# A change to a kernel

A Trainium2 kernel in Tile. Each change is traced through the code before it is run; then its result is given, and at the end why.

## The inputs

From the reference program:

~~~python
D_MODEL = 1024
BATCH = 1
SEQ = 512
DEPTH = 1
ROPE_THETA = 500000.0
EPS = 1e-6
Q_BLOCK = 128
NEG = -1e30
MLA_HEADS = 8
MLA_NOPE = 64
MLA_ROPE = 32
MLA_QK = MLA_NOPE + MLA_ROPE
MLA_V = 64
MLA_Q_LORA = 768
MLA_KV_LORA = 256
NSA_HEADS = 8
NSA_KV_GROUPS = 2
NSA_REP = NSA_HEADS // NSA_KV_GROUPS
NSA_HEAD = 64
NSA_ROT = NSA_HEAD // 4
CMP_LEN = 32
CMP_STRIDE = 16
CMP_HIDDEN = 256
SEL_LEN = 64
SEL_TOP = 8
SEL_Q_BLOCK = 64
WINDOW = 256
N_NSA_BRANCH = 3
FORCE_BONUS = 1e4
KV_W = NSA_KV_GROUPS * NSA_HEAD
N_BRANCH = 2
D_FF = -(-8 * D_MODEL // (3 * 256)) * 256
N_MOD = 6
IN_SIZES = (MLA_Q_LORA, MLA_KV_LORA, MLA_ROPE, NSA_HEADS * NSA_HEAD,
            KV_W, KV_W, KV_W, KV_W, KV_W, KV_W,
            NSA_HEADS * N_NSA_BRANCH, D_MODEL, D_MODEL)
D_IN = sum(IN_SIZES)
DEPTH_2 = 2
HEAD_DIM = 64
N_HEADS = D_MODEL // HEAD_DIM
N_HEADS_A = N_HEADS // 4
N_HEADS_B = N_HEADS // 4
N_HEADS_C = N_HEADS - N_HEADS_A - N_HEADS_B
WIDTH_A = N_HEADS_A * HEAD_DIM
def setup_inputs(seed=0):
    out = dict(first_inputs(seed))
    for name, value in second_inputs(seed + 1).items():
        if name != "x":
            out[name + "_2"] = value
    return out
def setup_inputs(seed=0):
    import zlib
    import numpy as np
    out = dict(_drawn_inputs(seed))
    spreads = {}
    factors = {'norm1_gain': 8.0,
     'mla_q_a_gain': 8.0,
     'mla_kv_a_gain': 8.0,
     'mla_q_gain': 8.0,
     'mla_k_gain': 8.0,
     'nsa_q_gain': 8.0,
     'nsa_kc_gain': 8.0,
     'nsa_ks_gain': 8.0,
     'nsa_kw_gain': 8.0,
     'cmp_pos_k': 8.0,
     'cmp_w1_k': 3.048,
     'cmp_w2_k': 3.172,
     'cmp_pos_v': 4.097,
     'norm2_gain': 7.092,
     'g_mix_2': 2.992,
     'lambda_k1_2': 4.108,
     'lambda_q2_2': 2.84,
     'g_diff_2': 42.848,
     'g_ffn_2': 7.945,
     'conv_b_2': 15.498,
     'g_final_2': 22.924}
    for name, (base, spread) in spreads.items():
        noise = np.random.default_rng([zlib.crc32(name.encode()), seed]).standard_normal(out[name].shape)
        drawn = base * np.exp(spread * noise) if base else spread * noise
        out[name] = __import__('jax').numpy.asarray(drawn.astype(out[name].dtype))
    for name, factor in factors.items():
        out[name] = (out[name] * factor).astype(out[name].dtype)
    return out
~~~

## The kernel

This version passes the check below. Parts that the changes do not touch are left out, as marked.

~~~python
import math
from contextlib import ExitStack
import concourse.bass as bass
import concourse.tile as tile
from concourse import mybir
from concourse._compat import with_exitstack
F32 = mybir.dt.float32
F32R = mybir.dt.float32r
I32 = mybir.dt.int32
AF = mybir.ActivationFunctionType
OP = mybir.AluOpType
AX = mybir.AxisListType
PSUM = bass.MemoryType.PSUM
S = 512
D = 1024
KD = D // 128
NB = S // 128
# ... lines 18 to 21 left out
INV = [
# ... lines 23 to 30 left out
C2 = 0.03125
C3 = math.floor((TWO_PI - C1 - C2) * 2.0 ** 20) / 2.0 ** 20
C4 = TWO_PI - C1 - C2 - C3
# ... lines 34 to 62 stand in the diff
RB = (0.24, 0.1, 0.1)
AT1 = (0, 6, 6, 6)
NA = (20, 25)
# ... lines 66 to 68 left out
WOUT = ("C", "AB")
@with_exitstack
def blocks_kernel(ctx: ExitStack, tc: tile.TileContext, A, out):
    nc = tc.nc
    V, SC, G, PE = nc.vector, nc.scalar, nc.gpsimd, nc.tensor
    cp = ctx.enter_context(tc.tile_pool(name="const", bufs=1))
    rp = ctx.enter_context(tc.tile_pool(name="raw", bufs=RAWS))
    wp = ctx.enter_context(tc.tile_pool(name="wsp", bufs=4))
    up = ctx.enter_context(tc.tile_pool(name="u", bufs=US))
    sp = ctx.enter_context(tc.tile_pool(name="small", bufs=12))
    pp = ctx.enter_context(tc.tile_pool(name="psum", bufs=2, space=PSUM))
    def U(shape=(128, 512), dt=F32, name="u"):
        return up.tile(list(shape), dt, name=name, tag="u")
    def SM(shape, name="sm"):
        w = 1
        for d in shape[1:]:
            w *= d
        if w <= 48:
            return sp.tile(list(shape), F32, name=name, tag="sm", bufs=16)
        return sp.tile(list(shape), F32, name=name, tag="sl", bufs=4)
    def PS(tag, shape=(128, 512), bufs=2):
        return pp.tile(list(shape), F32, name="ps_" + tag, tag=tag, bufs=bufs)
    def PD(shape=(128, 512)):
        return PS("d", shape, 2)
    def mm(o, l, r, start, stop):
        PE.matmul(o, lhsT=l, rhs=r, start=start, stop=stop)
    def tr(o, i):
        n = i.shape[0]
        PE.transpose(o, i, ident[:n, :n])
# ... lines 98 to 100 left out
    def f32(ap):
        return ap.bitcast(F32)
    def flat(t):
        return t.rearrange("p a b -> p (a b)")
    def raw_load(src, r0, nk, c0, n):
        t = rp.tile([128, nk, n], F32, name="raw", tag="raw")
        nc.sync.dma_start(
            out=t, in_=src[r0:r0 + 128 * nk, c0:c0 + n].rearrange("(k p) n -> p k n", p=128)
        )
        return t
# ... lines 111 to 114 left out
    def split(raw, eng=None, ins=None):
        if eng is None:
            eng = {"V": V, "G": G}[turn["pattern"][turn["i"] % len(turn["pattern"])]]
            turn["i"] += 1
        hi = wp.tile(list(raw.shape), F32R, name="whi", tag="whi")
        lo = wp.tile(list(raw.shape), F32R, name="wlo", tag="wlo")
        with ExitStack() as after:
            for i in gate:
                after.enter_context(tc.issue_after(i))
            a = SC.copy(hi, raw)
            b = eng.tensor_tensor(lo, raw, f32(hi), op=OP.subtract)
        if ins is not None:
            ins[:] = [a, b]
        return hi, lo
    def fm_weights(src, nk, c0, ncols, r0=0):
        for c in range(c0, c0 + ncols, 256):
            n = min(256, c0 + ncols - c)
            step = 1024 // n
            tiles = [[] for _ in range(n // 128)]
            for k0 in range(0, nk, step):
                k = min(step, nk - k0)
                hi, lo = split(raw_load(src, r0 + 128 * k0, k, c, n))
                for i in range(k):
                    for q in range(n // 128):
                        cs = slice(128 * q, 128 * q + 128)
# ... lines 140 to 142 left out
    def fm_start(parts, nk, X, nh=1):
        ps = [[PS(t, bufs=n) for t, n in (("d", 2), ("s", 3))] for _ in parts]
        ws = {}
# ... lines 146 to 162 left out
    def fm_product(src, nk, c0, ncols, X, evac, r0=0, m0=0):
        for m, tiles in fm_weights(src, nk, c0 + 128 * m0, ncols - 128 * m0, r0):
            m += m0
            ps = PD()
            n = len(tiles)
            for j, (k, hi, lo) in enumerate(tiles):
                xh, xl = X[k]
                mm(ps, hi, xh, j == 0, False)
                mm(ps, hi, xl, False, False)
                mm(ps, lo, xh, False, j == n - 1)
                yield 0.64
            evac(m, ps)
    def fm_halves(src, nk, c0, X, evac, r0=0):
        ws = [t for _, t in fm_weights(src, nk, c0, 256, r0)]
# ... lines 177 to 187 left out
    def tm_product(src, nk, cols, X, evac):
        n = sum(w for _, w in cols)
        step = min(nk, 1024 // n)
        parts = []
        def load(k0):
            k = min(step, nk - k0)
            raw = rp.tile([128, k, n], F32, name="raw", tag="raw")
            o = 0
            for c0, w in cols:
                nc.sync.dma_start(
                    out=raw[:, :, o:o + w],
                    in_=src[128 * k0:128 * (k0 + k), c0:c0 + w].rearrange("(k p) n -> p k n", p=128),
                )
                o += w
            parts.append(split(raw))
        for b in range(NB):
            ps = PD((128, n))
            for k in range(nk):
                xh, xl = X[k]
                xh, xl = xh[:, 128 * b:128 * b + 128], xl[:, 128 * b:128 * b + 128]
                while len(parts) * step < min(nk, k + AHEAD * step):
                    load(len(parts) * step)
                hi, lo = (t[:, k % step] for t in parts[k // step])
                mm(ps, xh, hi, k == 0, False)
                mm(ps, xh, lo, False, False)
                mm(ps, xl, hi, False, k == nk - 1)
                yield 0.00125 * n
            evac(b, ps)
    def run(*gens):
        for g in gens:
            for _ in g:
                pass
    def chain(*gens):
        for g in gens:
            yield from g
# ... lines 223 to 239 left out
    def after(gen, n, key):
        for i, c in enumerate(gen):
            if i == n:
                yield from mark(key)
            yield c
# ... lines 245 to 247 left out
    def merge(main, filler, ratio, finish=True):
# ... lines 249 to 251 left out
        def step():
# ... lines 253 to 281 left out
    def split_act(src_ap, shape=(128, 512), scale=None, name="x"):
        hi = U(shape, F32R, name + "h")
        lo = U(shape, F32R, name + "l")
# ... lines 285 to 289 left out
            last["lo"] = V.scalar_tensor_tensor(lo, src_ap, scale, f32(hi), op0=OP.mult, op1=OP.subtract)
# ... lines 291 to 293 left out
    G.affine_select(out=ident, in_=ident, pattern=[[-1, 128]], compare_op=OP.is_equal, fill=0.0,
                    base=0, channel_multiplier=1)
    ones = cp.tile([128, 1], F32, name="ones")
    V.memset(ones, 1.0)
    hsel = cp.tile([128, 2], F32, name="hsel")
# ... lines 299 to 301 left out
    mhalf = cp.tile([128, 64], F32, name="mhalf")
    V.memset(mhalf, -0.5)
    start = ExitStack()
    start.enter_context(tc.manual_schedule())
    ji = U((128, 512), I32, "ji")
# ... lines 307 to 342 stand in the diff
    V.tensor_scalar(maskC, jf, 0.0, BIG, op0=OP.is_gt, op1=OP.mult)
# ... lines 344 to 358 stand in the diff
        for d in dst.shape[1:]:
            w *= d
        m = mhalf[:, :w]
        if len(dst.shape) == 3:
            m = m.rearrange("p (a b) -> p a b", b=dst.shape[2])
        return G.tensor_tensor(dst, dst, m[:dst.shape[0]], op=OP.pow)
    cT = cp.tile([128, 8], F32, name="cT")
    c_in = vcols("c", 0, 8)
    SC.activation(cT, c_in, AF.Exp, scale=-1.0)
# ... lines 368 to 543 stand in the diff
        a = U((128, 9, 16), F32, "ang")
        V.tensor_tensor(a, posf[:, :, None].to_broadcast([128, 9, 16]),
                        invt[:, None, :].to_broadcast([128, 9, 16]), op=OP.mult)
# ... lines 547 to 552 left out
        q = U((128, 9, 16), F32, "angq")
        V.tensor_scalar(q, a, math.pi / 2, None, op0=OP.add)
        V.tensor_scalar(k, q, PI_F, -TWO_PI, op0=OP.is_gt, op1=OP.mult)
# ... lines 556 to 635 stand in the diff
    dump("h", H[0][0].bitcast(F32))
    late = ExitStack()
    for eng in ENDS:
        late.enter_context(tc.issue_after(eng))
# ... lines 640 to 642 left out
    def ev_cq(m, ps):
        a = sqa[0] if m < 6 else sqa[1]
        if m in (0, 6):
            SC.activation(a, ps, AF.Square)
        else:
            t = U(name="sq")
            SC.activation(t, ps, AF.Square)
            G.tensor_tensor(a, a, t, op=OP.add)
        CQ.append(split_act(ps, scale=vcol("q_a", m) if m < 6 else vcol("kv_a", m - 6), name="cq"))
    for m, ps in enumerate(d1p):
        ev_cq(m, ps)
    ENDS.append(last["lo"].ins)
    late.close()
    groups = adas(AG[0])
    run(blend(fm_product(w_in, KD, 768, 256, H, lambda m, ps: ev_cq(6 + m, ps)), groups, RB[0], False))
    gate.clear()
# ... lines 659 to 670 stand in the diff
        s = cp.tile([128, nb, 2, half], F32, name="s" + name)
        cv = cos[:, b0:b0 + nb, :].rearrange("p b (h s) -> p b h s", s=st)[:, :, :, 0]
        sv = sin[:, b0:b0 + nb, :].rearrange("p b (h s) -> p b h s", s=st)[:, :, :, 0]
        V.tensor_copy(c[:, :, 0], cv)
        V.tensor_copy(c[:, :, 1], cv)
# ... lines 676 to 699 left out
    def rope(eng, v, tab, b, half, n, p=128):
# ... lines 701 to 713 left out
        eng.tensor_tensor(a, x, cb, op=OP.mult)
        eng.tensor_tensor(r[:, :, 0:half], x[:, :, half:2 * half], s0, op=OP.mult)
        eng.tensor_tensor(r[:, :, half:2 * half], x[:, :, 0:half], s1, op=OP.mult)
        eng.tensor_tensor(x, a, r, op=OP.add)
    maskK = cp.tile([128, 4, 32], F32, name="maskK")
    V.tensor_copy(maskK, ki)
    V.tensor_scalar(maskK, maskK, 0.0, BIG, op0=OP.is_gt, op1=OP.mult)
# ... lines 721 to 728 left out
    V.tensor_reduce(ls, lt, axis=AX.X, op=OP.add)
    SC.activation(ls, ls, AF.Exp)
    V.tensor_tensor(lam, ls[:, 0], ls[:, 1], op=OP.subtract)
# ... lines 732 to 737 left out
    for a, n in zip(sqa, (768, 256)):
        ps = PS("t", (128, 4))
        for b in range(NB):
            mm(ps[:, b:b + 1], a[:, 128 * b:128 * b + 128], ones, True, True)
        r = cp.tile([128, 4], F32, name="rsa%d" % n)
# ... lines 743 to 749 stand in the diff
    gts = cp.tile([128, 4, 24], F32, name="gts")
    def vsplit(dst, src, scale=None):
        hi, lo = dst[:, :, 0:64], dst[:, :, 64:128]
        if scale is None:
            SC.copy(hi, src)
            V.tensor_tensor(lo, src, f32(hi), op=OP.subtract)
        else:
            SC.activation(hi, src, AF.Copy, scale=scale)
            V.scalar_tensor_tensor(lo, src, scale, f32(hi), op0=OP.mult, op1=OP.subtract)
    def ev0(b, ps):
        NQ.append(U((128, 8, 64), F32, "nq"))
        SC.copy(kpe[:, b], ps[:, 0:32])
# ... lines 762 to 774 stand in the diff
        SC.copy(NK[b][:, 2:4], ps[:, 128:256].rearrange("p (h d) -> p h d", d=64))
        vsplit(VSW[b][:, 2:4], ps[:, 256:384].rearrange("p (h d) -> p h d", d=64))
        SC.activation(gts[:, b], ps[:, 384:408], AF.Exp, scale=-1.0)
    def to_fm(src, w, o=0):
        ps = PS("t")
        for b in range(NB):
            tr(ps[:w, 128 * b:128 * b + 128], src[b][:, o:o + w])
        return ps[:w]
    def key0(kind, q):
        return max(0, q - 2) if kind == "win" else 0
    def scores(passes, mask, scale, kind, res, gate=None, tok=None):
        mn = SM((128, 4))
        den = SM((128, 4))
        r = SM((128, 4))
# ... lines 789 to 795 left out
        def qk(q):
            if q >= 2:
                tiles[q] = PS("s", bufs=3)
            k0 = key0(kind, q)
# ... lines 800 to 804 left out
        def softmax(q):
# ... lines 806 to 810 left out
            SC.activation(P[q], P[q], AF.Exp, scale=-1.0 if tok is None else tok[1][:, q:q + 1],
                          bias=mn[:, q:q + 1], accum_out=den[:, q:q + 1])
# ... lines 813 to 831 left out
                {"V": V, "G": G}[NORM[q]].tensor_scalar(P[q], P[q], r[:, q:q + 1], None, op0=OP.mult)
    def apply_v(P, kind, po, vf, start, stop):
        spans = [(kb, kb, min(NB, kb + 3) if kind == "win" else NB) for kb in range(NB)]
        groups = [[spans[0]], [spans[1], spans[3]], [spans[2]]]
        pend = []
        for gi, gr in enumerate(groups):
# ... lines 838 to 846 left out
            if o <= 256:
                both = U((128, 2, o), F32R, "pt")
                hi, lo = both[:, 0], both[:, 1]
            else:
                hi = U((128, o), F32R, "pth")
                lo = U((128, o), F32R, "ptl")
# ... lines 853 to 859 left out
        for i, (q0, w, hi, lo, kb) in enumerate(pend):
# ... lines 861 to 898 left out
    V.tensor_tensor(kps, kpe, kpe, op=OP.mult)
    V.tensor_reduce(ssp, kps, axis=AX.X, op=OP.add)
# ... lines 901 to 910 left out
    def mla_q(hg):
# ... lines 912 to 922 left out
    def mla_k(hg):
# ... lines 924 to 943 left out
    def mla_unit(hg, h, pair, ratio):
# ... lines 945 to 953 left out
        def first():
            rate[0] = ratio
            qh, ql = st.pop("q")
            kh, kl = st.pop("k")
            st["P"] = []
            yield from scores([(qh, kh), (qh, kl), (ql, kh)], maskC, 1.0, "full", st["P"],
                              tok=(rq[hg][:, :, h], rqn[hg][:, :, h]))
            normalise(*st["P"][0])
# ... lines 962 to 967 left out
    run(mla_k(0), mla_q(0))
    rsq = [SM((128, 2, 8)) for _ in range(2)]
    def nsa_prep():
        rsk = SM((128, 4, 4))
        for b in range(NB):
            t = U((128, 4, 64), F32, "sq")
            SC.activation(t, NK[b], AF.Square)
            V.tensor_reduce(rsk[:, b], t, axis=AX.X, op=OP.add)
            yield 0.4
        rsqrt_cols(rsk, rsk, 64)
        V.tensor_scalar(gts, gts, 1.0, None, op0=OP.add)
        V.reciprocal(gts, gts)
        yield 3.0
        for b in range(NB):
# ... lines 982 to 988 stand in the diff
                t = U((128, 8, 64), F32, "sq")
                SC.activation(t, NQ[2 * i + j], AF.Square)
                V.tensor_reduce(rsq[i][:, j], t, axis=AX.X, op=OP.add)
# ... lines 992 to 1002 stand in the diff
            G.tensor_tensor(NQ[b], NQ[b], rsq[b // 2][:, b % 2, :, None].to_broadcast([128, 8, 64]), op=OP.mult)
            rope(G, NQ[b], T16q, b, 8, 8)
# ... lines 1005 to 1021 stand in the diff
                for lp in range(2):
                    G.tensor_tensor(T[64 * lp:64 * lp + 64, :, g],
                                    cv[64 * g:64 * g + 64, :, jh:jh + 31, lp],
                                    pv_[64 * g:64 * g + 64, jh, :, lp, None].to_broadcast([64, 8, 31]),
                                    op=OP.add)
                yield 0.5
            CT[i].append(split_act(T, (128, 8, 2, 31), name="T"))
            yield 0.5
    CH = []
    def cmp_hidden(i):
        w1 = A[("cmp_w1_k", "cmp_w1_v")[i]][0]
        ph = PD((128, 256))
        for jh, (th, tl) in enumerate(CT[i]):
            for q in range(2):
                wh, wl = split(raw_load(w1, 1024 * jh + 512 * q, 4, 0, 256))
# ... lines 1037 to 1049 left out
        SC.dma_start(out=t, in_=w.rearrange("(k p) n -> p k n", p=128))
# ... lines 1051 to 1053 left out
        for _ in range(2):
# ... lines 1055 to 1058 left out
    def cmp_end():
        cmp_tiles()
        w2k, w2v = (load_w2(A[n][0]) for n in ("cmp_w2_k", "cmp_w2_v"))
        def turn(t):
            p2 = PS("t", (128, 2, 62))
# ... lines 1064 to 1066 left out
        p2 = turn(CH[0])
        h1 = SM((128, 2, 62))
        SC.activation(h1, p2, AF.Copy, scale=0.5)
        yield 1.0
        p2 = turn(CH[1])
# ... lines 1072 to 1110 left out
        res = []
        for src, name in ((kh, "ka"), (kl, "kl")):
# ... lines 1113 to 1127 left out
    def stack_q(src, o, scale=None):
# ... lines 1129 to 1146 left out
    def nsa_units(g):
# ... lines 1148 to 1191 left out
        def unit(r_, br, hd):
# ... lines 1193 to 1195 left out
            def first():
                rate[0] = RU[4 * g + r_]
                qa = heads[r_]
                ka, kl = (KS_, KW_)[br - 1][g]
                st["P"] = []
                yield from scores([(qa, ka), (qa, kl)], (maskC, maskW)[br - 1], SC8, kind,
                                  st["P"], gv[:, :, h, br])
                normalise(*st["P"][0])
# ... lines 1204 to 1224 left out
    def gate_product(i, m0=0, n=KD):
# ... lines 1226 to 1229 left out
        yield from fm_product(w_in, KD, (2360, 3384)[i], 128 * n, H, ev, m0=m0)
    M1 = [None] * KD
    def y_product(i, wo, O):
# ... lines 1233 to 1238 left out
        if i == 0:
            yield from fm_product(wo, 4, 0, 1024, O, ev)
        else:
            yield from fm_start([(wo, 0, 0, ev), (wo, 256, 0, lambda m, ps: ev(m + 2, ps))], 4, O)
# ... lines 1243 to 1265 stand in the diff
                blend(gate_product(0, 0, GH), chain(nsa_prep(), nsa_keys(), mark("nsa")), 1.0),
                cmp_hidden(0), cmp_hidden(1), blend(gate_product(0, GH), chain(cmp_end(), mark("cmp")), RC),
                blend(chain(need("om4"), y_product(0, A["w_o_mla"][0], OM), gate_product(1)),
                      adas(AG[1]), RB[1]), load_x()), rate)
    run(y_product(1, A["w_o_nsa"][0], ON))
    gth = cp.tile([128, 8], F32, name="gth")
    V.tensor_scalar(gth, mod[:, 16:24], 0.5, None, op0=OP.mult)
    def sq_acc(acc, m, src, th=slice(0, S)):
        if m == 0:
            acc += [U(name="acc"), U(name="sql")]
        t = acc[0] if m == 0 else acc[1] if m == KD - 1 else U(name="sq")
        SC.activation(t[:, th], src, AF.Square)
        if 0 < m < KD - 1:
            G.tensor_tensor(acc[0][:, th], acc[0][:, th], t[:, th], op=OP.add)
    def rstd_half(acc, h, r):
        ps = PS("o", (128, 2), 1)
# ... lines 1282 to 1288 left out
        ps = PS("t", (128, 4))
# ... lines 1290 to 1299 left out
        ps = PS("t")
# ... lines 1301 to 1309 left out
    acc = []
    def ev_out(m, ps, th=slice(0, S)):
# ... lines 1312 to 1316 left out
        fm_product(wo, KD, 0, 768, M1, ev_out, m0=4))
    g2 = cp.tile([128, 8], F32, name="g2")
    V.scalar_tensor_tensor(g2, mod[:, 32:40], 1.0, vcols("norm2_gain", 0, 8),
                           op0=OP.add, op1=OP.mult)
    H = []
    def norm2(h, acc):
# ... lines 1323 to 1328 left out
        for k in range(KD):
            if h == 0:
                H.append((U(dt=F32R, name="hh"), U(dt=F32R, name="hl")))
            hi, lo = (t[:, th] for t in H[k])
# ... lines 1333 to 1344 left out
        G.iota(ji, pattern=[[1, 512]], base=-384, channel_multiplier=-1)
# ... lines 1346 to 1355 left out
        V.tensor_scalar(mt, mf, 0.0, BIG, op0=OP.is_equal, op1=OP.mult)
        V.tensor_tensor(maskD, maskC, mt, op=OP.add)
# ... lines 1358 to 1360 left out
    NH = 2
    lo_engine(LO[1])
    HF = KF // NH
    acc1, acc = acc, []
    XS = []
# ... lines 1366 to 1376 left out
    for part in range(NH):
# ... lines 1378 to 1405 left out
    for l in range(2):
# ... lines 1407 to 1411 left out
        H = XS
# ... lines 1413 to 1417 left out
        QUADS = {
# ... lines 1419 to 1460 left out
            V.scalar_tensor_tensor(of, of, vcol("g_diff", l), pb, op0=OP.mult, op1=OP.mult)
# ... lines 1462 to 1485 left out
            def first():
                rate[0] = R2["A"]
                ops = st.pop("ops")
                st["P"] = []
                for c in range(2):
                    yield from scores([ops[c]], maskC, 1.0, "full", st["P"])
                (P0, r0), (P1, r1) = st["P"]
                V.tensor_scalar(r1, r1, lam[:, l:l + 1], None, op0=OP.mult)
                normalise(P0, r0, ND)
                for q in range(NB):
                    V.scalar_tensor_tensor(P0[q], P1[q], r1[:, q:q + 1], P0[q], op0=OP.mult, op1=OP.add)
# ... lines 1497 to 1517 left out
            def first():
                rate[0] = ratio
                stk = pair["q"][hh]
                ka, kl = pair["k"][hh]
                st["P"] = []
                yield from scores([(stk, ka), (stk, kl)], mask, SC8, "full", st["P"])
                normalise(*st["P"][0])
# ... lines 1525 to 1564 left out
        acc = []
        XS = [None] * KD
# ... lines 1567 to 1570 left out
        ks = sorted(QUADS[nm][7] + pr for nm in ORDER if nm not in "".join(WOUT) for pr in range(2))
# ... lines 1572 to 1581 left out
        rows = scale_rows(acc)
        H = XS
        acc = []
        XS = []
        lo_engine(LO[3])
        def conv(ps, j):
# ... lines 1588 to 1595 left out
        for part in range(NH):
# ... lines 1597 to 1629 left out
            cols = 768 if part == NH - 1 and l == 1 else 1024
            run(fm_product(A["w_down_2"][l], HF, 0, cols, F, upd, r0=128 * HF * part))
        dump("xin%d" % (l + 1), X[0])
    def final(h):
        r = SM((128, 2))
        yield from rstd_half(acc, h, r)
        for b in range(2):
            o = 256 * h + 128 * b
            for i in range(2):
                ps = PD() if h and not b else PS("t")
                for k in range(4):
                    tr(ps[:, 128 * k:128 * k + 128], X[4 * i + k][:, o:o + 128])
                t = U(name="outt")
                if i == 0:
                    SC.activation(t, ps, AF.Copy, scale=r[:, b:b + 1])
                else:
                    V.tensor_scalar(t, ps, r[:, b:b + 1], None, op0=OP.mult)
                nc.sync.dma_start(out=out[0, o:o + 128, 512 * i:512 * i + 512], in_=t)
# ... lines 1648 to 1668 stand in the diff
    with tile.TileContext(nc) as tc:
        blocks_kernel(tc, aps, out)
    r = run_bass_kernel_spmd(nc, [arrays], core_ids=[0])
    return r.results[0]["out_0"]
~~~

## The check

Each version is built for the chip and then run in the instruction-level simulator with its race detector on. The run must end, and the outputs must be finite and agree with the reference within bounds. A version can fail by a data race, a semaphore race, a deadlock, NaN or inf, wrong values, a read of memory that it has not written, or a refusal by the build. The simulator fills memory that was never written with NaN and refuses most reads of bytes that still belong to an earlier tile. Tile gives a tile its slot at its first write; tiles of one tag take their slots in the order in which the code first writes them, while other ready work may be reordered; a deadlock over slots is found when the kernel is built. The race detector takes semaphore waits and drains, with what follows from them, as order. Queue order serves between TensorE's matmuls and transposes, except in the row-tile case below; on another engine it does not order a compute instruction's write after an earlier compute instruction's read, whatever the distance. It also counts as data races, when nothing orders them, two engines on one PSUM bank and 32-partition quadrant, reads included; two matmuls from different row tiles of one tiling mode into one bank and quadrant; and two Pool instructions in which different Q7 cores both read or both write the same 16 partitions, the cores being counted from each operand's start partition. A wait on an engine's compute instruction covers its earlier compute instructions. Most reads of SBUF or PSUM bytes last written under another tensor's name are refused, padding included.

## Change 1, to the kernel above

~~~diff
--- before.py
+++ after.py
@@ -34,29 +34,23 @@
 PI_F = 3.1415925
 DUMP = None
 RAWS = 4
-US = 67
+US = 66
 RM = (2.2,) * 8
 RN = 1.65
 RC = 1.55
 GH = 5
 RU = (1.6, 1.6, 1.6, 1.6, 1.6, 1.6, 1.6, 1.4)
 LO = ("V", "V", "V", "V")
-ADA = ()
-AU = 1
 NORM = "VVVV"
 ND = "VVVV"
 R2 = dict(A=2.6, B=1.7, C=2.5, D=1.7)
 AHEAD = 2
-AQ = 2
-XT, MS = 1, 3
-ANG = 3
+ANG = 5
 WO1 = (3, 2, 0, 1)
 WO2 = (3, 1, 0, 2)
 LAG1 = (0, 1, 3, 3)
 LAG2 = (0, 1, 2, 3)
 WV = (1, 1, 1, 1)
-XA = 1
-AR = 3
 ORDER = "CABD"
 DW = 5
 AG = ((4, 5, 6), (7, 8, 9), (10, 11))
@@ -307,36 +301,27 @@
     G.iota(ji, pattern=[[1, 512]], base=-384, channel_multiplier=-1)
     ki = U((128, 4, 32), I32, "ki")
     G.iota(ki, pattern=[[-128, 4], [16, 32]], base=31, channel_multiplier=-1)
-    xtm = []
-    for b in range(NB):
-        t = [U(name="xtm") for _ in range(2)]
-        for i in range(2):
-            nc.sync.dma_start(out=t[i], in_=A["x"][0, 128 * b:128 * b + 128, 512 * i:512 * i + 512])
-        xtm.append(t)
+    cols0 = cp.tile([128, 64], F32, name="cols0")
+    SC.dma_start(out=cols0, in_=A["cols0"])
+    xk = []
+    for k in range(KD):
+        xk.append(U(name="xk"))
+        (SC if k % 2 else nc.sync).dma_start(out=xk[k], in_=A["xT"][128 * k:128 * k + 128])
+    cols1 = cp.tile([128, 63], F32, name="cols1")
     col = {}
-    def load_vectors(eng, name, rows):
-        vec = cp.tile([128, 128], F32, name=name)
-        if name == "vb":
-            V.memset(vec, 1.0)
+    for t, rows in ((cols0, (("c", 8), ("ada_b", 48), ("norm1_gain", 8))),
+                    (cols1, (("q_a", 6), ("kv_a", 2), ("norm2_gain", 8), ("g_mix", 16), ("g_ffn", 16),
+                             ("g_diff", 2), ("g_final", 8), ("mla_q", 1), ("mla_k", 1), ("nsa_q", 1),
+                             ("nsa_ks", 1), ("nsa_kw", 1)))):
         o = 0
-        for nm, ap, n in rows:
-            if nm == "g_diff":
-                for i in range(2):
-                    eng.dma_start(out=vec[o:o + 2, 64 * i:64 * i + 64], in_=ap)
-            elif isinstance(ap, list):
-                for c, part in ap:
-                    eng.dma_start(out=vec[o:o + 1, c:c + part.shape[1]], in_=part)
-            else:
-                eng.dma_start(out=vec[o:o + n, :], in_=ap.rearrange("(r c) -> r c", c=128))
-            col[nm] = (name, o)
+        for nm, n in rows:
+            col[nm] = (t, o)
             o += n
-        return name, vec, o
-    def turn_vectors(name, vec, o):
-        psv = PS("t")
-        tr(psv[:, :o], vec[:o])
-        vT = cp.tile([128, o], F32, name=name + "T")
-        V.tensor_copy(vT, psv[:, :o])
-        vT_of[name] = vT
+    def vcols(nm, i, n):
+        t, o = col[nm]
+        return t[:, o + i:o + i + n]
+    def vcol(nm, i):
+        return vcols(nm, i, 1)
     jf = U((128, 512), F32, "jf")
     V.tensor_copy(jf, ji)
     maskC = cp.tile([128, 512], F32, name="maskC")
@@ -344,15 +329,6 @@
     maskW = cp.tile([128, 384], F32, name="maskW")
     V.tensor_scalar(maskW, jf[:, 128:512], -256.0, BIG, op0=OP.is_le, op1=OP.mult)
     V.tensor_tensor(maskW, maskW, maskC[:, 128:512], op=OP.add)
-    vT_of = {}
-    def vcols(nm, i, n):
-        name, o = col[nm]
-        return vT_of[name][:, o + i:o + i + n]
-    def vcol(nm, i):
-        return vcols(nm, i, 1)
-    va = load_vectors(SC, "va", [("c", A["c"][0], 8), ("ada_b", A["ada_b"][0], 48),
-                             ("norm1_gain", A["norm1_gain"][0], 8)])
-    turn_vectors(*va)
     def rsqrt_cols(dst, src, n, d=1):
         V.tensor_scalar(dst, src, d / n, d * EPS, op0=OP.mult, op1=OP.add)
         w = 1
@@ -368,176 +344,107 @@
     V.tensor_scalar(cT, cT, 1.0, None, op0=OP.add)
     V.reciprocal(cT, cT)
     V.tensor_tensor(cT, cT, c_in, op=OP.mult)
+    scb = cp.tile([128, D], F32, name="scb")
+    for i in range(2):
+        ps = PS("t")
+        for j in range(4):
+            tr(ps[:, 128 * j:128 * j + 128], cT[:, 4 * i + j:4 * i + j + 1].to_broadcast([128, 128]))
+        if i:
+            V.tensor_copy(scb[:, 512:], ps)
+        else:
+            SC.copy(scb[:, :512], ps)
     mod = cp.tile([128, 48], F32, name="mod")
-    def ada_out(g, ps):
-        V.tensor_tensor(mod[:, 4 * g:4 * g + 4], ps, vcols("ada_b", 4 * g, 4), op=OP.add)
-    def ada_sums(ws, pool=False, n=512):
-        acc = U(name="acc")[:, :n]
-        for k in range(KD):
-            w = ws[k] if isinstance(ws, list) else ws(k)
-            if k == 0:
-                (G if pool else V).tensor_scalar(acc, w, cT[:, 0:1], None, op0=OP.mult)
-            elif pool:
-                G.tensor_scalar(w, w, cT[:, k:k + 1], None, op0=OP.mult)
-                G.tensor_tensor(acc, acc, w, op=OP.add)
-            else:
-                V.scalar_tensor_tensor(acc, w, cT[:, k:k + 1], acc, op0=OP.mult, op1=OP.add)
-            if k == KD - 1:
-                ada_acc[id(ws)] = acc
-            yield 0.25
-    ada_acc = {}
-    def col_sums(dst, acc, n):
-        ps = PS("t", (128, n, 128))
-        for i in range(n):
-            tr(ps[:, i], acc[:, 128 * i:128 * i + 128])
-        V.tensor_reduce(dst, ps, axis=AX.X, op=OP.add)
-    def ada_end(g, ws):
-        sums = SM((128, 4))
-        col_sums(sums, ada_acc.pop(id(ws)), 4)
-        ada_out(g, sums)
-    def ada(g):
-        raws = {}
-        def w(k):
-            if AU:
-                t = U(name="aw")
-                nc.sync.dma_start(out=t, in_=A["ada_w"][0][128 * k:128 * k + 128, 512 * g:512 * g + 512])
-                return t
-            if k % 2 == 0:
-                raws[0] = raw_load(A["ada_w"][0], 128 * k, 2, 512 * g, 512)
-            return raws[0][:, k % 2]
-        yield from ada_sums(w, g in ADA)
-        ada_last.append((g, w))
-        yield 0.0
-    ada_last = []
+    macc = cp.tile([128, 2, 48], F32, name="macc")
+    def ada_part(w, m, h):
+        V.tensor_tensor_reduce(w, w, scb[:, 512 * h:512 * h + 512], 1.0, 0.0, OP.mult, OP.add, macc[:, h, m:m + 1])
     def adas(groups):
-        if not groups:
-            return
         for g in groups:
-            for i, c in enumerate(ada(g)):
-                yield c
-                if i == 4 and ada_last:
-                    ada_end(*ada_last.pop())
-        ada_end(*ada_last.pop())
-        yield 0.0
+            for m in range(4 * g, 4 * g + 4):
+                for h in range(2):
+                    w = U(name="aw")
+                    nc.sync.dma_start(out=w, in_=A["ada_wT"][128 * m:128 * m + 128, 512 * h:512 * h + 512])
+                    ada_part(w, m, h)
+                    yield 0.25
+            ms = mod[:, 4 * g:4 * g + 4]
+            V.tensor_tensor(ms, macc[:, 0, 4 * g:4 * g + 4], macc[:, 1, 4 * g:4 * g + 4], op=OP.add)
+            V.tensor_tensor(ms, ms, vcols("ada_b", 4 * g, 4), op=OP.add)
+            yield 0.0
     w_in = A["w_in"][0]
-    ada_sc = A["ada_w"][0].rearrange("k (a n) -> k a n", n=D)
-    CH1 = ((0, 2), (2, 2), (4, 2), (6, 2))
-    def mod1_load(c):
-        k0, n = CH1[c]
-        res = []
-        step = 2 // n
-        for k in range(0, KD, step):
-            t = U((128, step, 2, 128 * n), name="aw")
-            for i in range(step):
-                nc.sync.dma_start(out=t[:, i], in_=ada_sc[128 * (k + i):128 * (k + i) + 128, 0:2,
-                                                          128 * k0:128 * (k0 + n)])
-                res.append(flat(t[:, i]))
-        return res
-    aw, d1w = [], {}
-    def d1_load(c):
-        aw.append(mod1_load(c))
-        d1w["a", c] = raw_load(w_in, 256 * c, 2, 0, 512)
-        if c in (0, 2):
-            d1w["b", c // 2] = raw_load(w_in, 512 * (c // 2), 4, 512, 256)
-    d1_load(0)
-    d1_load(1)
-    d1_load(2)
-    def bcast(src, reps, n):
-        return bass.AP(tensor=src.tensor, offset=src.offset,
-                       ap=[[0, 128]] + ([[0, reps]] if reps > 1 else []) + [[1, n]])
+    d1a, d1w = {}, {}
+    def d1_load(k):
+        d1a[k] = []
+        for i in range(2):
+            t = rp.tile([128, D], F32, name="aw", tag="raw")
+            m = KD * i + k
+            nc.sync.dma_start(out=t, in_=A["ada_wT"][128 * m:128 * m + 128])
+            d1a[k].append(t)
+    def d1_weights(k):
+        t = U(name="wa")
+        nc.sync.dma_start(out=t, in_=w_in[128 * k:128 * k + 128, 0:512])
+        if k % 2 == 0:
+            d1w["b", k // 2] = U((128, 2, 256), F32, "wb")
+            nc.sync.dma_start(out=d1w["b", k // 2],
+                              in_=w_in[128 * k:128 * k + 256, 512:768].rearrange("(k p) n -> p k n", p=128))
+        d1w[k] = (t, d1w["b", k // 2][:, k % 2])
+    for k in range(2):
+        d1_load(k)
+        d1_weights(k)
     gq = cp.tile([128, 96], F32, name="gq")
     gk = cp.tile([128, 96], F32, name="gk")
     gn = cp.tile([128, 4, 64], F32, name="gn")
-    def load_gains():
-        G.dma_start(out=gq, in_=bcast(A["mla_q_gain"], 1, 96))
-        G.dma_start(out=gk, in_=bcast(A["mla_k_gain"], 1, 96))
-        for i, nm in enumerate(("nsa_q_gain", "nsa_ks_gain", "nsa_kw_gain", "nsa_kc_gain")):
-            G.dma_start(out=gn[:, i, :], in_=bcast(A[nm], 1, 64))
-    lamv = cp.tile([128, 4, 2, 32], F32, name="lamv")
+    lamv = U((128, 4, 2, 32), F32, "lamv")
+    cvT = cp.tile([128, 2, 4, 44], F32, name="cvT")
+    posT = U((128, 2, 32), F32, "posT")
     posi = cp.tile([128, 9], I32, name="posi")
     invt = cp.tile([128, 16], F32, name="invt")
-    def load_positions():
-        G.memset(posi, 0)
-        G.dma_start(out=posi[:, 0:4], in_=A["positions"][0].rearrange("(b p) -> p b", p=128),
-                     allow_slow_non_contiguous=True)
-        G.dma_start(out=posi[:, 4:8], in_=A["positions_2"][0].rearrange("(b p) -> p b", p=128),
-                     allow_slow_non_contiguous=True)
-        pc31 = A["positions"][0]
-        for g in range(2):
-            G.dma_start(out=posi[31 * g:31 * g + 31, 8:9],
-                         in_=bass.AP(tensor=pc31.tensor, offset=pc31.offset + 31, ap=[[16, 31], [1, 1]]),
-                         allow_slow_non_contiguous=True)
-        for j in range(16):
-            G.memset(invt[:, j:j + 1], INV[j])
-    def load_lam():
-        for i, nm in enumerate(("lambda_q1_2", "lambda_q2_2", "lambda_k1_2", "lambda_k2_2")):
-            G.dma_start(out=lamv[:, i].rearrange("p a b -> p (a b)"), in_=bcast(A[nm], 1, 64))
-    convs = []
-    def load_conv():
-        for l in range(2):
-            cts = [U((88, 128), F32, "cv") for _ in range(2)]
-            G.dma_start(out=cts[0], in_=A["conv_w_2"][l, 0:2].rearrange("w (m c) -> (w m) c", c=128))
-            G.dma_start(out=cts[1][0:44], in_=A["conv_w_2"][l, 2].rearrange("(m c) -> m c", c=128))
-            G.dma_start(out=cts[1][44:88], in_=A["conv_b_2"][l].rearrange("(m c) -> m c", c=128))
-            convs.append(cts)
-    ss = SM((128, 4, 2))
+    for j in range(16):
+        G.memset(invt[:, j:j + 1], INV[j])
+    def load_small():
+        nc.sync.dma_start(out=posi, in_=A["posi"])
+        nc.sync.dma_start(out=cols1, in_=A["cols1"])
+    def load_late():
+        for t, nm in ((gq, "mla_q_gains"), (gk, "mla_k_gains"), (flat(gn), "nsa_gains"),
+                      (lamv.rearrange("p a b c -> p (a b c)"), "lambdas"),
+                      (cvT.rearrange("p a b c -> p (a b c)"), "conv"), (flat(posT), "cmp_pos")):
+            nc.sync.dma_start(out=t, in_=A[nm])
+    ps = PS("t", (128, 4))
+    for k in range(KD):
+        sq = U(name="sq")
+        if k % 2:
+            V.tensor_tensor(sq, xk[k], xk[k], op=OP.mult)
+        else:
+            SC.activation(sq, xk[k], AF.Square)
+        for b in range(NB):
+            mm(ps[:, b:b + 1], sq[:, 128 * b:128 * b + 128], ones, k == 0 and b == 0, k == KD - 1 and b == NB - 1)
+    rs1 = SM((128, 4))
+    rsqrt_cols(rs1, ps, D)
+    rb1 = PS("t")
     for b in range(NB):
-        for i in range(2):
-            junk = U(name="junk")
-            if i == 0:
-                SC.activation(junk, xtm[b][i], AF.Square, accum_out=ss[:, b, i:i + 1])
-            else:
-                V.tensor_tensor_reduce(junk, xtm[b][i], xtm[b][i], 1.0, 0.0, OP.mult, OP.add,
-                                       ss[:, b, i:i + 1])
-    ss1 = SM((128, 4))
-    V.tensor_tensor(ss1, ss[:, :, 0], ss[:, :, 1], op=OP.add)
-    rs1 = SM((128, 4))
-    rsqrt_cols(rs1, ss1, D)
-    xn = []
-    def x_hat(q):
-        i, o = q // 2, 256 * (q % 2)
-        for b in range(NB):
-            x = xtm[b][i][:, o:o + 256]
-            if q == 0 and b >= 2:
-                V.tensor_scalar(x, x, rs1[:, b:b + 1], None, op0=OP.mult)
-            else:
-                SC.activation(x, x, AF.Copy, scale=rs1[:, b:b + 1])
-    def x_turn(k):
-        ps = PS("t")
-        c = 128 * (k % 4)
-        for b in range(NB):
-            tr(ps[:, 128 * b:128 * b + 128], xtm[b][k // 4][:, c:c + 128])
-        t = U(name="xn")
-        SC.copy(t, ps)
-        xn.append(t)
+        tr(rb1[:, 128 * b:128 * b + 128], rs1[:, b:b + 1].to_broadcast([128, 128]))
     g1 = cp.tile([128, 8], F32, name="g1")
     mod_sc = mod[:, 0:16].rearrange("p (a m) -> p a m", a=2)
+    macc_sc = macc[:, 0, 0:16].rearrange("p (a m) -> p a m", a=2)
     bias_sc = vcols("ada_b", 0, 16).rearrange("p (a m) -> p a m", a=2)
-    mod1 = []
-    def mod1_sum(c):
-        acc = ada_acc.pop(id(aw[c]))
-        n = CH1[c][1]
-        ps = PS("t", (128, 2, n))
-        for i in range(2 * n):
-            mm(ps[:, i // n, i % n:i % n + 1], acc[:, 128 * i:128 * i + 128], ones, True, True)
-        mod1.append(ps)
-    def mod1_end(c):
-        k, n = CH1[c]
-        V.tensor_tensor(mod_sc[:, :, k:k + n], mod1[c], bias_sc[:, :, k:k + n], op=OP.add)
-        V.scalar_tensor_tensor(g1[:, k:k + n], mod[:, 8 + k:8 + k + n], 1.0, vcols("norm1_gain", k, n),
+    def mod1_part(k, i):
+        t = d1a[k][i]
+        V.tensor_tensor_reduce(t, t, scb, 1.0, 0.0, OP.mult, OP.add, macc[:, 0, KD * i + k:KD * i + k + 1])
+    def mod1_end(k):
+        V.tensor_tensor(mod_sc[:, :, k], macc_sc[:, :, k], bias_sc[:, :, k], op=OP.add)
+        V.scalar_tensor_tensor(g1[:, k:k + 1], mod[:, 8 + k:9 + k], 1.0, vcol("norm1_gain", k),
                                op0=OP.add, op1=OP.mult)
+    def x_hat(k):
+        V.tensor_tensor(xk[k], xk[k], rb1, op=OP.mult)
+    def w_split(k):
+        hi = wp.tile([128, 768], F32R, name="whi", tag="whi")
+        lo = wp.tile([128, 768], F32R, name="wlo", tag="wlo")
+        for t, cs in zip(d1w[k], (slice(0, 512), slice(512, 768))):
+            a = SC.copy(hi[:, cs], t)
+            b = G.tensor_tensor(lo[:, cs], t, f32(hi[:, cs]), op=OP.subtract)
+        last_w[:] = [a, b]
+        return hi, lo
     H = []
     d1p = [PS(t, bufs=n) for t, n in (("d", 2), ("d", 2), ("s", 3), ("s", 3), ("s", 3), ("o", 1))]
     last_w = []
-    sums = {}
-    def mod1_step(q, n):
-        if q not in sums:
-            sums[q] = ada_sums(aw[q], n=256 * CH1[q][1])
-        if n:
-            for _ in range(n):
-                next(sums[q])
-        else:
-            run(sums[q])
     def angles():
         posf = cp.tile([128, 9], F32, name="posf")
         V.tensor_copy(posf, posi)
@@ -556,80 +463,45 @@
         V.tensor_tensor(q, q, k, op=OP.add)
         V.tensor_scalar(q, q, PI_F, -PI_F, op0=OP.min, op1=OP.max)
         return a, q
-    mod1_step(0, 2)
+    mod1_part(0, 0)
     x_hat(0)
-    x_turn(0)
-    x_turn(1)
-    mod1_step(0, 0)
-    wa = split(d1w["a", 0], G)
-    mod1_sum(0)
-    mod1_step(1, AQ)
-    for c, (k0, n) in enumerate(CH1):
-        more = c + 1 < len(CH1)
-        mod1_end(c)
-        ks = range(k0, k0 + n)
-        for k in ks:
-            hi = U(dt=F32R, name="hh")
-            SC.activation(hi, xn[k], AF.Identity, scale=g1[:, k:k + 1], bias=mod[:, k:k + 1])
-            H.append((hi, U(dt=F32R, name="hl")))
-        for k in ks:
-            last_h = SC.activation(xn[k], xn[k], AF.Identity, scale=g1[:, k:k + 1], bias=mod[:, k:k + 1])
-        if more and AR:
-            mod1_step(c + 1, AR)
-        for k in ks:
-            last_v = V.tensor_tensor(H[k][1], xn[k], f32(H[k][0]), op=OP.subtract)
-        if c == 0:
-            wb = split(d1w["b", 0], G)
-            load_positions()
+    mod1_part(0, 1)
+    w = w_split(0)
+    for k in range(KD):
+        mod1_end(k)
+        more = k + 1 < KD
+        hi = U(dt=F32R, name="hh")
+        lo = U(dt=F32R, name="hl")
+        SC.activation(hi, xk[k], AF.Identity, scale=g1[:, k:k + 1], bias=mod[:, k:k + 1])
+        last_h = SC.activation(xk[k], xk[k], AF.Identity, scale=g1[:, k:k + 1], bias=mod[:, k:k + 1])
+        H.append((hi, lo))
         if more:
-            x_hat(c + 1)
-            mod1_step(c + 1, 0)
-        if c == 0:
-            d1_load(3)
-        if c == 1:
-            load_gains()
-            load_lam()
-            vb = load_vectors(nc.sync, "vb", [("q_a", A["mla_q_a_gain"][0], 6), ("kv_a", A["mla_kv_a_gain"][0], 2),
-                                     ("norm2_gain", A["norm2_gain"][0], 8),
-                                     ("g_mix", A["g_mix_2"].rearrange("l n -> (l n)"), 16),
-                                     ("g_ffn", A["g_ffn_2"].rearrange("l n -> (l n)"), 16),
-                                     ("g_diff", A["g_diff_2"], 2),
-                                     ("g_final", A["g_final_2"], 8),
-                                     ("mla_q", [(0, A["mla_q_gain"][:, 0:64])], 1),
-                                     ("mla_k", [(0, A["mla_k_gain"][:, 0:64])], 1)]
-                              + [(nm, [(c, A[nm + "_gain"][:, 16:64]) for c in (16, 80)], 1)
-                                 for nm in ("nsa_q", "nsa_ks", "nsa_kw")])
-        if c == ANG:
+            mod1_part(k + 1, 0)
+        last_v = V.tensor_tensor(lo, xk[k], f32(hi), op=OP.subtract)
+        if k + 2 < KD:
+            d1_load(k + 2)
+            d1_weights(k + 2)
+        elif k + 2 == KD:
+            load_small()
+            load_late()
+        if more:
+            x_hat(k + 1)
+            mod1_part(k + 1, 1)
+        if k == ANG:
             angs = angles()
-        def first(m, ks):
-            w, o = (wa, 128 * m) if m < 4 else (wb, 128 * m - 512)
-            ws = [[t[:, k % (2 if m < 4 else 4), o:o + 128] for t in w] for k in ks]
-            for k, (wh, wl) in zip(ks, ws):
-                mm(d1p[m], wh, H[k][0], k == 0, False)
-                mm(d1p[m], wl, H[k][0], False, False)
-            for k, (wh, wl) in zip(ks, ws):
-                mm(d1p[m], wh, H[k][1], False, k == KD - 1)
+        wh, wl = w
+        if more:
+            w = w_split(k + 1)
         for m in range(6):
-            first(m, ks)
-            if more and m == XT:
-                for k in range(2 * c + 2, 2 * c + 4):
-                    x_turn(k)
-            if not more and m == 1:
-                turn_vectors(*vb)
-            if more and m == MS:
-                mod1_sum(c + 1)
-                if c + 2 < len(CH1):
-                    mod1_step(c + 2, AQ)
-        if more:
-            wa = split(d1w["a", c + 1], G, last_w)
-        if c == 1:
-            load_conv()
-            wb = split(d1w["b", 1], G)
-        if c == ANG:
-            sin = U((128, 9, 16), F32, "sin")
-            cos = U((128, 9, 16), F32, "cos")
-            SC.activation(sin, angs[0], AF.Sin)
-            SC.activation(cos, angs[1], AF.Sin)
+            cs = slice(128 * m, 128 * m + 128)
+            mm(d1p[m], wh[:, cs], hi, k == 0, False)
+            mm(d1p[m], wl[:, cs], hi, False, False)
+        for m in range(6):
+            mm(d1p[m], wh[:, 128 * m:128 * m + 128], lo, False, k == KD - 1)
+    sin = U((128, 9, 16), F32, "sin")
+    cos = U((128, 9, 16), F32, "cos")
+    SC.activation(sin, angs[0], AF.Sin)
+    SC.activation(cos, angs[1], AF.Sin)
     start.close()
     gate[:] = [last_h.ins, last_v.ins]
     ENDS = [last_v.ins] + [i.ins for i in last_w]
@@ -659,12 +531,6 @@
     late = ExitStack()
     for eng in ENDS:
         late.enter_context(tc.issue_after(eng))
-    cvT = cp.tile([128, 2, 4, 44], F32, name="cvT")
-    for l in range(2):
-        for hf, ct in enumerate(convs[l]):
-            pc = PS("t")
-            tr(pc[:, :88], ct)
-            V.tensor_copy(cvT[:, l, 2 * hf:2 * hf + 2, :].rearrange("p a b -> p (a b)"), pc[:, :88])
     def rope_tables(name, b0, nb, half):
         st = 16 // half
         c = cp.tile([128, nb, 2, half], F32, name="c" + name)
@@ -743,7 +609,7 @@
         rsqrt_cols(r, ps, n)
         rsa.append(r)
     kpe = cp.tile([128, 4, 32], F32, name="kpe")
-    NQ, NK, KCV, VSW = [], [], [], []
+    NQ, NK, VSW = [], [], []
     def pairs(lst, name):
         t = U((128, 2, 256), F32, name)
         lst += [t[:, 0], t[:, 1]]
@@ -762,13 +628,15 @@
         V.tensor_copy(NQ[b][:, 0:6], ps[:, 32:416].rearrange("p (h d) -> p h d", d=64))
     def ev1(b, ps):
         if b % 2 == 0:
-            pairs(KCV, "kcv")
             pairs(NK, "nk")
             for i in (-2, -1):
                 NK[i] = NK[i].rearrange("p (h d) -> p h d", d=64)
         SC.copy(NQ[b][:, 6:8], ps[:, 0:128].rearrange("p (h d) -> p h d", d=64))
-        SC.copy(KCV[b], ps[:, 128:384])
-        V.tensor_copy(NK[b][:, 0:2], ps[:, 384:512].rearrange("p (h d) -> p h d", d=64))
+        V.tensor_copy(NK[b][:, 0:2], ps[:, 128:256].rearrange("p (h d) -> p h d", d=64))
+    KCV = []
+    def ev_kcv(m, ps):
+        KCV.append(U(name="kcv"))
+        SC.copy(KCV[m], ps)
     def ev2(b, ps):
         VSW.append(U((128, 4, 128), F32R, "vsw"))
         vsplit(VSW[b][:, 0:2], ps[:, 0:128].rearrange("p (h d) -> p h d", d=64))
@@ -982,7 +850,6 @@
             G.tensor_tensor(NK[b], NK[b], rsk[:, b, :, None].to_broadcast([128, 4, 64]), op=OP.mult)
             rope(G, NK[b], T16k, b, 8, 4)
             yield 2.0
-    pts = []
     def nsa_norm_q():
         for i in range(2):
             for j in range(2):
@@ -992,11 +859,6 @@
                 yield 0.6
             rsqrt_cols(rsq[i], rsq[i], 64)
             yield 0.6
-        for i in range(2):
-            pt = SM((32, 128))
-            for j in range(2):
-                SC.dma_start(out=pt[:, 64 * j:64 * j + 64], in_=A[("cmp_pos_k", "cmp_pos_v")[i]][0])
-            pts.append(pt)
     def nsa_prep_q():
         yield 3.0
         for b in range(NB):
@@ -1005,17 +867,8 @@
             yield 0.6
     CT = [[], []]
     def cmp_prep(i):
-        pt = pts[i]
-        pps = PS("t")
-        tr(pps[:, :32], pt)
-        posT = SM((128, 32))
-        V.tensor_copy(posT, pps[:, :32])
-        cps = to_fm(KCV, 128, 128 * i)
-        cT_ = U(name="cT_")
-        SC.copy(cT_, cps)
-        yield 1.0
-        cv = cT_.rearrange("p (n j q) -> p j n q", j=8, q=2)
-        pv_ = posT.rearrange("p (l j q) -> p l j q", l=2, q=2)
+        cv = KCV[i].rearrange("p (n j q) -> p j n q", j=8, q=2)
+        pv_ = posT[:, i].rearrange("p (l j q) -> p l j q", l=2, q=2)
         for jh in range(2):
             T = U((128, 8, 2, 31), F32, "T")
             for g in range(2):
@@ -1243,23 +1096,14 @@
             yield from fm_product(wo, 4, 0, 1024, O, ev, m0=4)
     X = []
     def load_x():
-        for i in range(2):
-            ts = []
-            for b in range(2 * i, 2 * i + 2):
-                t = rp.tile([128, D], F32, name="xtm", tag="raw")
-                nc.sync.dma_start(out=t, in_=A["x"][0, 128 * b:128 * b + 128, :])
-                ts.append(t)
-            for k in range(KD):
-                if i == 0:
-                    X.append(U(name="X"))
-                ps = PS("t", (128, 256))
-                for b in range(2):
-                    tr(ps[:, 128 * b:128 * b + 128], ts[b][:, 128 * k:128 * k + 128])
-                SC.copy(X[k][:, 256 * i:256 * i + 256], ps)
-                yield 0.6
+        for k in range(KD):
+            X.append(U(name="X"))
+            nc.sync.dma_start(out=X[k], in_=A["xT"][128 * k:128 * k + 128])
+            yield 0.1
     units += nsa_units(0) + nsa_units(1)
     merge(pipeline(units, WO1, LAG1),
-          chain(after(tm_product(w_in, KD, [(1440, 512)], H, ev1), 6, "mla0"),
+          chain(after(tm_product(w_in, KD, [(1440, 128), (1824, 128)], H, ev1), 6, "mla0"),
+                fm_product(w_in, KD, 1568, 256, H, ev_kcv),
                 blend(chain(mla_k(1), mla_q(1)), nsa_norm_q(), 0.3),
                 blend(after(tm_product(w_in, KD, [(1952, 408)], H, ev2), 8, "mla1"),
                       chain(nsa_prep_q(), cmp_prep(0), cmp_prep(1)), 0.9),
@@ -1648,21 +1492,52 @@
                 yield 0.0
     run(beside(fm_halves(A["w_down_2"][1], HF, 768, F, lambda q, th, ps: upd(6 + q, ps, th), 128 * HF),
                final(0), FA), final(1))
-_INS = ["x", "c", "positions", "ada_w", "ada_b", "norm1_gain", "w_in", "mla_q_a_gain", "mla_w_q_b",
-        "mla_kv_a_gain", "mla_w_kv_b", "mla_q_gain", "mla_k_gain", "nsa_q_gain", "nsa_kc_gain",
-        "nsa_ks_gain", "nsa_kw_gain", "cmp_pos_k", "cmp_w1_k", "cmp_w2_k", "cmp_pos_v", "cmp_w1_v",
-        "cmp_w2_v", "w_o_mla", "w_o_nsa", "w_out", "norm2_gain", "ffn_w_gate", "ffn_w_up",
-        "ffn_w_down", "positions_2", "g_mix_2", "w_in_2", "w_out_2", "lambda_q1_2", "lambda_k1_2",
-        "lambda_q2_2", "lambda_k2_2", "g_diff_2", "g_ffn_2", "w_up_2", "conv_w_2", "conv_b_2",
-        "w_down_2", "g_final_2"]
+_INS = ["w_in", "mla_w_q_b", "mla_w_kv_b", "cmp_w1_k", "cmp_w2_k", "cmp_w1_v", "cmp_w2_v", "w_o_mla",
+        "w_o_nsa", "w_out", "ffn_w_gate", "ffn_w_up", "ffn_w_down", "w_in_2", "w_out_2", "w_up_2", "w_down_2"]
+def layout(inputs):
+    import numpy as np
+    def cols(a):
+        return np.asarray(a).reshape(-1, 128).T
+    def rows(*names):
+        return np.tile(np.concatenate([np.asarray(inputs[n]).reshape(-1) for n in names]), (128, 1))
+    def padded(nm, parts):
+        a = np.ones((128, 1), np.float32)
+        g = np.asarray(inputs[nm]).reshape(-1)
+        for at, i, j in parts:
+            a[at:at + j - i, 0] = g[i:j]
+        return a
+    res = {nm: inputs[nm] for nm in _INS}
+    res["xT"] = np.asarray(inputs["x"])[0].T
+    res["ada_wT"] = np.asarray(inputs["ada_w"])[0].T
+    res["cols0"] = np.concatenate([cols(inputs[n]) for n in ("c", "ada_b", "norm1_gain")], 1)
+    res["cols1"] = np.concatenate(
+        [cols(inputs[n]) for n in ("mla_q_a_gain", "mla_kv_a_gain", "norm2_gain", "g_mix_2", "g_ffn_2")]
+        + [np.tile(np.asarray(inputs["g_diff_2"]).T, (2, 1)), cols(inputs["g_final_2"])]
+        + [padded(n, [(0, 0, 64)]) for n in ("mla_q_gain", "mla_k_gain")]
+        + [padded(n, [(16, 16, 64), (80, 16, 64)]) for n in ("nsa_q_gain", "nsa_ks_gain", "nsa_kw_gain")], 1)
+    p1, p2 = (np.asarray(inputs[n])[0] for n in ("positions", "positions_2"))
+    posi = np.zeros((128, 9), p1.dtype)
+    posi[:, 0:4] = p1.reshape(NB, 128).T
+    posi[:, 4:8] = p2.reshape(NB, 128).T
+    posi[0:62, 8] = np.tile(p1[31::16], 2)
+    res["posi"] = posi
+    res["mla_q_gains"] = rows("mla_q_gain")
+    res["mla_k_gains"] = rows("mla_k_gain")
+    res["nsa_gains"] = rows("nsa_q_gain", "nsa_ks_gain", "nsa_kw_gain", "nsa_kc_gain")
+    res["lambdas"] = rows("lambda_q1_2", "lambda_q2_2", "lambda_k1_2", "lambda_k2_2")
+    taps = np.concatenate([np.asarray(inputs["conv_w_2"]), np.asarray(inputs["conv_b_2"])[:, None]], 1)
+    res["conv"] = taps.reshape(2, 4, 44, 128).transpose(3, 0, 1, 2).reshape(128, -1)
+    res["cmp_pos"] = np.concatenate([np.tile(np.asarray(inputs[n])[0].T, (2, 1))
+                                     for n in ("cmp_pos_k", "cmp_pos_v")], 1)
+    return res
 def kernel(**inputs):
     import numpy as np
     import concourse.bacc as bacc
     from concourse.bass_utils import run_bass_kernel_spmd
     nc = bacc.Bacc("TRN2", target_bir_lowering=False, num_devices=1)
     arrays, aps = {}, {}
-    for name in _INS:
-        a = np.ascontiguousarray(inputs[name])
+    for name, a in layout(inputs).items():
+        a = np.ascontiguousarray(a)
         arrays["in_" + name] = a
         aps[name] = nc.dram_tensor("in_" + name, a.shape, mybir.dt.from_np(a.dtype), kind="ExternalInput").ap()
     out = nc.dram_tensor("out_0", (1, S, D), F32, kind="ExternalOutput").ap()
~~~

### Trace

1. Hunks in diff order.
 - Constants: `US` 67 to 66, `ANG` 3 to 5; `ADA, AU, AQ, XT, MS, XA, AR` go.
 - Loads: `cols0`, `cols1` (const pool), eight `xk` in tag `u`; `load_vectors`/`turn_vectors` go, `vcols` reads `cols0`/`cols1`.
 - Ada: `scb` [128,1024] and `macc` [128,2,48] in const; `adas` uses `tensor_tensor_reduce` on `u` tiles.
 - First product: `d1_load` (tag `raw`), `d1_weights` (tag `u`), `load_small`, `load_late`, squares into one `t` bank, `rb1` in another, one loop over `k` of 8 with six `d1p` banks.
 - `cvT` is loaded by DMA instead of transposed; `lamv`, `posT` move to tag `u`.
 - `KCV` becomes feature-major through `ev_kcv`; `cmp_prep` reads `posT` directly; `load_x` loads X by DMA.
 - Host `layout` builds the new arrays.

2. Vectors. `cols0` is 8+48+8 = 64 columns, as allocated; `cols1` is 6+2+8+16+16+2+8+5 = 63, as allocated. The host concatenation follows the same order. `c_in` reads `cols0` after `SC.dma_start(out=cols0, ...)` in code order, and Tile places the wait. The layout closes.

3. `scb`. `tr(ps[:, 128*j:...], cT[:, 4*i+j:...].to_broadcast([128,128]))` gives out[p,r] = cT[r,4i+j], so column 512i+128j+r holds element 128(4i+j)+r of the silu of c, on every partition. `cT` is [128,8], indices 0 to 7. Both halves of `scb` are written, by ScalarE and VectorE, before `mod1_part`.

4. Ada sums. `ada_wT` row 128m+p dotted with `scb` is mod element 128m+p. First trip m=0, `macc[:,0,0]`; k=7, i=1 gives m=15. `mod1_end(k)` reads `macc_sc[:, :, k]`, which is columns k and 8+k, both written by `mod1_part(k,0)` and `(k,1)` before it. Does anything read `macc[:,1,0:16]`, which stays unwritten? `adas` begins with group 4, columns 16 to 19, and writes both halves there. No reader is left.

5. Squares. Only k=0,b=0 carries start. By the Trainium skill's PSUM page, that start clears the written-bits of the whole bank over its quadrants, here all 128 partitions; the b=1..3 columns at k=0 then overwrite and set their bits, and k=1..7 add. `rsqrt_cols(rs1, ps, D)` reads after the last. VectorE has one PSUM input there. Banks: d 2 + s 3 + o 1 + t 2 = 8. Could `rb1` be lost while `x_hat` still needs it? No other `t` tile is taken in the loop, and its slot holds through its last reader, `x_hat(7)`.

6. Raw slots, four of 4096 bytes. `d1_load(0)` and `d1_load(1)` fill all four. In trip k=0 `d1_load(2)` needs the two slots of `d1a[0]`, whose last readers `mod1_part(0,0)` and `mod1_part(0,1)` stand before the loop. At k=5 `d1_load(7)` reuses `d1a[5]`, read by trip 4. No cycle forms.

7. `u` slots in the opening part. Counting every tile even without release: `ji`, `ki`, `jf` 3, `xk` 8, `sq` 8, `wa` 8, `wb` 4, H 16, `lamv` and `posT` 2, a handful for angles, `sin`, `cos` 2: below 66. Later pressure cannot be formed from the printed lines.

8. Space. Const gains `scb` 4096, `macc` 384, `cols0` 256, `cols1` 252; it loses two 512-byte vectors, their transposes of about 500 bytes together, and `lamv` 1024; one `u` slot of 2048 goes. Growth is a few hundred bytes, and the whole total cannot be formed.

9. Moved small loads: who writes `posi`, and when? Formerly `G.memset(posi, 0)` and DMAs in `load_positions()` ran at c=0, with `angles()` at c=3. Now the only writer is `nc.sync.dma_start(out=posi, in_=A["posi"])` inside `load_small()`, called under `elif k + 2 == KD`. With KD = 8 that is trip k=6. The reader is `V.tensor_copy(posf, posi)` inside `angles()`, called under `if k == ANG` with `ANG = 5`.

10. Trips by hand. k=0: 2<8, `d1_load(2)`; no angles. k=4: `d1_load(6)`; no angles. k=5: 7<8, so `d1_load(7)` and `d1_weights(7)`, and the `elif` is not reached; then `k == ANG` holds and `angles()` reads all of `posi`. k=6: 8==8, `load_small()` writes `posi` for the first time. k=7: neither branch.

11. Does any earlier line fill `posi`? Between its allocation and the loop no line does; `invt` is set there, by `G.memset(invt[:, j:j + 1], INV[j])`. The setup memset of `posi` is removed with `load_positions`. Could scheduling lift the DMA ahead of the copy? Dependencies follow code order: a write after a read must wait for that read, and the part lies in `tc.manual_schedule()`. So the read of `posi` precedes its first write on any schedule, and as a first-written-later tile it has no slot or data at that point.

12. Other moved reads. `cols1` is first read by `vcol("q_a", m)` in `ev_cq`, after the loop; `gq`, `cvT`, `lamv` and `posT` likewise. `KCV[i]`: `fm_product` over columns 1568 to 1823 gives m=0,1, each [128,512]; the token product now takes 1440..1567 and 1824..1951, matching `ev1`'s 0:128 and 128:256. `posT[:, i]` has 32 columns duplicated on both 64-partition halves, as the view needs. X equals `xT` blocks. These close.

13. Forecast: one fault is certain on every schedule, the copy of `posi` in trip 5 ahead of its only write in trip 6. It should be met as a read of memory never written, possibly already when the tile is found to have no writer at that read. Later `u` pressure and the space total are the other doubts and are only possible.

Verdict before the run: it reads memory that it has not written, or goes out of bounds (chance of passing: 4 in 100).

### Result

The version read memory that it had not written, or went out of bounds.

~~~text
RuntimeError: Attempt to read data for sbuf tensor posi_156 (id: 42) accessed memory that's uninitialized
~~~

## Trying a fix

Steps 9 to 11 already found this fault: `posi_156` in the message is the tile `posi`, copied by `angles()` at `ANG = 5`, one trip before `load_small()` runs. The repair must put that load ahead of the loop; `ANG` can then stay 5.

~~~diff
--- before.py
+++ after.py
@@ -403,4 +403,5 @@
         nc.sync.dma_start(out=posi, in_=A["posi"])
         nc.sync.dma_start(out=cols1, in_=A["cols1"])
+    load_small()
     def load_late():
         for t, nm in ((gq, "mla_q_gains"), (gk, "mla_k_gains"), (flat(gn), "nsa_gains"),
@@ -483,5 +484,4 @@
             d1_weights(k + 2)
         elif k + 2 == KD:
-            load_small()
             load_late()
         if more:
~~~

Both tiles of `load_small()` lie in the const pool, so calling it once before the loop takes no further slot or byte. The DMA now precedes `V.tensor_copy(posf, posi)` in code order, and Tile makes the copy wait for it. `cols1` is only read after the loop. What remains is a fault that the early stop hid, such as a wrong value or a race in the later parts; the trace found none, so passing is likely. Chance of passing: 85 in 100.

The patched version passed the check.

The run confirms that the load ahead of the loop closes the refused read; the patched version was not run on a chip. The patch cures the fault and only gives up the late place of two small loads: on the sync queue, `posi` and `cols1` now stand ahead of `d1_load(2)`. The load did not have to go ahead of the loop, as was written before the run: setting `ANG` to 6 would also put the read after the write, since `load_small()` precedes `angles()` within a trip.

## Why change 1 failed

The deciding rule comes from the code and the run: dependencies follow code order, so a DMA written later cannot supply an earlier copy, and the simulator refuses a copy's read of bytes that were never written. Before the change, the memset and the position loads were called in an earlier trip than the angles.

A chip would be harmed too: the code shows the angles computed from whatever bytes the tile held, so the rope tables would be wrong (not run).

The trace in hindsight. The forecast was right. Steps 9 to 11 decided it, and they hold.

Step 7's later `u` pressure and step 8's space total rested on left-out lines. The patched version passed with the same `US = 66`, which settles both for this check, and its outputs agree with the reference, which bears out the layout and column checks of steps 2 to 5 and 12.

To carry over. When a load moves into a branch of an unrolled loop and its reader hangs on another trip constant, work out both trip numbers and confirm that the write is traced first, especially where the change also removes an earlier memset.
